# A change to a kernel

A Trainium2 kernel in raw Bass. Each change is traced through the code before it is run; then its result is given, and at the end why.

## The inputs

From the reference program:

~~~python
D_MODEL = 1024
BATCH = 1
SEQ = 512
DEPTH = 2
RW_HEADS = 8
RW_HEAD_DIM = 64
RW_WIDTH = RW_HEADS * RW_HEAD_DIM
RW_DECAY_RANK = 64
RW_ICLR_RANK = 64
RW_GATE_RANK = 128
RW_COLS = 3 * RW_WIDTH + RW_DECAY_RANK + RW_ICLR_RANK + RW_GATE_RANK
RW_GN_EPS = 64e-5
RET_HEADS = 4
RET_QK_DIM = 64
RET_V_DIM = 128
RET_QK_WIDTH = RET_HEADS * RET_QK_DIM
RET_V_WIDTH = RET_HEADS * RET_V_DIM
RET_COLS = 2 * RET_QK_WIDTH + 2 * RET_V_WIDTH
RET_CHUNK = 128
ROPE_BASE = 10000.0
SG_GROUPS = 4
SG_CHUNK = 128
SG_WIDTH = 512
SG_GROUP_DIM = SG_WIDTH // SG_GROUPS
SG_COLS = 2 * SG_WIDTH
N_BRANCH = 3
BRANCH_WIDTH = 512
GATE_COLS = N_BRANCH * D_MODEL
IN_COLS = RW_COLS + RET_COLS + SG_COLS + GATE_COLS
D_FF = 2816
CONV_WIDTH = 3
EPS = 1e-6
DEPTH_2 = 1
MEM_LEN = 256
HEAD_DIM = 64
CONV_CH = D_MODEL // 4
ATTN_HEADS = (3 * D_MODEL // 4) // HEAD_DIM
ATTN_WIDTH = ATTN_HEADS * HEAD_DIM
MIX_WIDTH = CONV_CH + ATTN_WIDTH
IN_WIDTH = 2 * CONV_CH + 3 * ATTN_WIDTH
MEM_HEADS = 4
def setup_inputs(seed=0):
    out = dict(first_inputs(seed))
    for name, value in second_inputs(seed + 1).items():
        if name != "x":
            out[name + "_2"] = value
    return out
def setup_inputs(seed=0):
    import zlib
    import numpy as np
    out = dict(_drawn_inputs(seed))
    spreads = {}
    factors = {'rw_w_up': 8.0,
     'rw_a0': 2.961,
     'rw_k_k': 3.79,
     'rw_k_a': 2.928,
     'rw_lnx_g': 2.936,
     'sg_ln_g': 3.261,
     'sg_ln_b': 5.347,
     'conv_ln_g_2': 3.464,
     'conv_ln_b_2': 4.935,
     'conv_out_g_2': 4.209,
     'xattn_norm_g_2': 8.0,
     'mem_norm_g_2': 8.0,
     'b_group_2': 26.408,
     'b_router_2': 58.08,
     'final_norm_g_2': 7.918,
     'moe_norm_g_2': 8.0}
    for name, (base, spread) in spreads.items():
        noise = np.random.default_rng([zlib.crc32(name.encode()), seed]).standard_normal(out[name].shape)
        drawn = base * np.exp(spread * noise) if base else spread * noise
        out[name] = __import__('jax').numpy.asarray(drawn.astype(out[name].dtype))
    for name, factor in factors.items():
        out[name] = (out[name] * factor).astype(out[name].dtype)
    return out
~~~

## The kernel

This version passes the check below. Parts that the changes do not touch are left out, as marked.

~~~python
from contextlib import ExitStack
import numpy as np
import concourse.bass as bass
from concourse import mybir
F32 = mybir.dt.float32
F32R = mybir.dt.float32r
ALU = mybir.AluOpType
ACT = mybir.ActivationFunctionType
AX = mybir.AxisListType
P = 128
D = 1024
S = 512
KD = D // P
DEPTH = 2
RW_W = 512
RW_T = 14
# ... lines 17 to 65 left out
    return ap.rearrange("p a b -> p (a b)")
class Named:
# ... lines 68 to 73 stand in the diff
    for s in sems["all"]:
        sync.sem_clear(s)
def sem_set(nc, ctx, prefix, names):
    named, every = {}, []
    for n in names.split():
        n, _, k = n.partition("*")
        made = [ctx.enter_context(nc.semaphore(f"{prefix}_{n}{i if k else ''}")) for i in range(int(k or 1))]
        named[n] = made if k else made[0]
        every += made
# ... lines 83 to 95 left out
class FrontWork:
    def __init__(self, nc, T, homes):
        def at(home, skip, name, *shape, dt=F32):
            return over(nc, home + skip * 1024, "front_" + name, *shape, dt=dt)
# ... lines 100 to 102 left out
        scaled = at(runs, 0, "scaled_a", 4, S), at(beta, 0, "scaled_b", 4, S)
        self.early_lo = lambda k: early_lo[k // 4][:, k % 4, :]
        self.scaled = lambda k: scaled[k // 4][:, k % 4, :]
# ... lines 106 to 125 left out
def front_phase(nc, T, f, stale, weights, layer, R, homes, y_ret, y_sg):
    p, nxt = R.p, T.sems["next"]
    jobs, half = 2 * FRONT_CHUNKS, KD // 2
    col = lambda name, j: T.lc[:, LCOLS[name][0] + j:LCOLS[name][0] + j + 1]
    B = FrontWork(nc, T, homes)
    qk, vt, g, u, v = B.qk, B.vt, B.g, y_sg, B.v
    def h_parts(n):
        if Z_JOBS <= n < EARLY_JOBS:
            return (lambda k: B.early_hi[:, k, :]), B.early_lo
        return (lambda k: T.h_hi[:, k, :]), (lambda k: T.h_lo[:, k, :])
# ... lines 136 to 142 stand in the diff
        def raw(c, t):
            s = c % 2
# ... lines 145 to 147 left out
        def split(w, c, t):
            if token_chunk(c):
                return w[:, t, :, :].rearrange("p k c -> p (k c)").rearrange("p (k c) -> p k c", k=half)
            return w[:, t, :, :]
# ... lines 152 to 154 left out
        def _(sync):
# ... lines 156 to 165 left out
            for c in range(2, FRONT_CHUNKS):
                sync.wait_ge(f["w_lo"], 2 * (c - 2) + 2)
                sync.dma_start(T.w[:, c % 2, 0:KD * 256], weights(FRONT_ORDER[c])).then_inc(f["w_full"][c % 2], 16)
# ... lines 169 to 179 left out
            sync.wait_ge(f["masks_loaded"], 16)
        @block.gpsimd
# ... lines 182 to 188 stand in the diff
                pool.wait_ge(f["centred"], m + 1)
                nc.gpsimd.tensor_tensor(v[:, m, :], v[:, m, :], B.rows[:, 0, :], ALU.mult).then_inc(f["scaled"], 1)
                pool.wait_ge(f["scaled"], m + 1)
# ... lines 192 to 204 left out
                    grow((n - 26) // 2)
        @block.tensor
# ... lines 207 to 213 stand in the diff
                    pe.wait_ge(f["early_hi"], KD)
                    pe.wait_ge(f["early_lo"], KD)
                for m in range(4):
# ... lines 217 to 219 left out
                    for lhs, w in ((h_hi, hi), (h_lo, hi), (h_hi, lo)):
                        if w is lo and m == 0:
                            pe.wait_ge(f["w_lo"], n + 1)
                        for k in range(half):
                            mm = nc.tensor.matmul(bank, lhs(half * t + k)[:, m * P:m * P + P], w[:, k, :],
                                                  start=t == 0 and m % 2 == 0 and k == 0 and lhs is h_hi and w is hi,
                                                  stop=t == 1 and m % 2 == 1 and k == half - 1 and w is lo)
                    if t == 1 and m == 1:
                        mm.then_inc(f["half"], 1)
                mm.then_inc(f["done"], 1)
# ... lines 230 to 247 stand in the diff
                pe.wait_ge(f["rotated"], 4)
                for jc in range(4):
# ... lines 250 to 253 left out
            def values(h):
# ... lines 255 to 259 left out
                for jc in range(4):
                    pe.wait_ge(f["decayed"], 4 * h + jc + 1)
                    mm = nc.tensor.matmul(T.ps[6][:, jc * P:S], vt[:, jc, h * P:h * P + P],
                                          B.sc[:, jc, 0:S - jc * P], start=(jc == 0), stop=(jc == 3),
                                          skip_group_check=True)
# ... lines 265 to 327 left out
        def _(act):
            def high(n):
                c, t = n // 2, n % 2
                if c < 2:
                    act.wait_ge(nxt["w_full"][c], 16)
                else:
                    act.wait_ge(f["w_full"][c % 2], 16 * (c // 2))
                nc.scalar.copy(split(w_hi, c, t), raw(c, t)).then_inc(f["w_hi"], 1)
# ... lines 336 to 363 left out
            def square(h):
                act.wait_ge(f["summed"], h + 1)
                nc.scalar.activation(B.ret_tmp[:, 1, :], T.ps[6][:, :], ACT.Square).then_inc(f["squared"], 1)
# ... lines 367 to 371 left out
            def low_rank():
                act.wait_ge(f["shifted"], 2)
                act.wait_ge(nxt["cols"], 16)
# ... lines 375 to 399 left out
            def take_rk(j):
                if j == 0:
# ... lines 402 to 409 stand in the diff
                if n == 8:
                    act.wait_ge(f["early_lo"], KD)
# ... lines 412 to 415 left out
                if n + 2 < jobs:
                    high(n + 2)
# ... lines 418 to 603 left out
def rwkv_chunk_phases(nc, T, pre, rec, R, home, fetch_first):
# ... lines 605 to 629 left out
    for c in range(NCH // 4):
# ... lines 631 to 743 left out
        with nc.Block() as block:
# ... lines 745 to 777 left out
            def _(act):
                for n, B, first, bank in steps:
                    right, u, change, y = T.ps[bank:bank + 4]
                    act.wait_ge(rec["right_done"], n + 1)
                    nc.scalar.copy(flat(Rs[:, :, :]), right[:, 0:PAIRS * C]).then_inc(rec["right_taken"], 1)
# ... lines 783 to 785 left out
                    nc.scalar.copy(R.y[:, :, chunk_tokens(4 * c + n)], y[:, 0:PAIRS * C].rearrange(
                        "p (j t) -> p j t", j=PAIRS)).then_inc(rec["y_taken"], 1)
            @block.vector
            def _(dve):
                for n, B, first, bank in steps:
# ... lines 791 to 798 left out
                                            ALU.mult).then_inc(rec["state_ready"], 1)
RWKV_PRE_SEMS = "turned turned_taken t1_done t1_taken lt_ready bt_ready dve products masked x_ready xt_ready step_done"
# ... lines 801 to 807 stand in the diff
def back_chunk(n):
    if n < OUTS:
# ... lines 810 to 817 left out
def back_fetch(T, sems, layer):
    def fetch(sync, c):
        s, full = c % 2, sems["w_full"][c % 2]
        if c < 12:
            part = pick(T.dram["w_merge"], layer, 4 * BACK_ORDER[c // 4] + c % 4)
            sync.dma_start(T.merge_first[:, :] if c == 0 else T.w[:, s, 0:12 * 256], part).then_inc(full, 16)
# ... lines 824 to 834 left out
class BackWork:
    def __init__(self, nc, home):
        def at(skip, name, *shape, dt=F32):
            return over(nc, home + int(skip * 1024), "back_" + name, *shape, dt=dt)
        self.y_hi, self.y_lo = at(24, "y_hi", 12, S, dt=F32R), at(0, "y_lo", 12, S, dt=F32R)
        self.merged, self.m_lo = at(52, "merged", KD, S), at(52, "m_lo", KD, S, dt=F32R)
        self.sq, self.up, self.rstd = at(70, "sq", PAIRS, S), at(86, "up", RW_W), at(124, "rstd", PAIRS, S)
# ... lines 842 to 848 stand in the diff
    B = BackWork(nc, home)
    xT, h_hi, h_lo = T.xT, T.h_hi, T.h_lo
    y_tiles = {0: slice(8, 12), 1: slice(0, 4), 2: slice(4, 8)}
    halves = (slice(0, S // 2), slice(S // 2, S))
    col = lambda name, j: T.lc[:, LCOLS[name][0] + j:LCOLS[name][0] + j + 1]
    fetch = back_fetch(T, f, layer)
    nxt = T.sems["next"]
    y_rw = R.y
    y = [part[:, k, :] for part in (y_ret, y_sg, y_rw) for k in range(4)]
    def raw(n):
        c = back_chunk(n)
        s = c % 2
        if n < OUTS:
            tile, branch = n // 2, n % 2
            k, cols = slice(KD, 12) if branch else slice(0, KD), slice((tile % 2) * P, (tile % 2) * P + P)
            w = T.w[:, s, 0:12 * 256] if c else T.merge_first
            return w.rearrange("p (k c) -> p k c", k=12)[:, k, cols]
# ... lines 866 to 877 left out
    def split(w, n):
        return w[:, n % 2, 0:depth(n), :]
    with nc.Block() as block:
        @block.sync
        def _(sync):
            clear(sync, stale)
            clear(sync, nxt)
            sync.dma_start(B.up[:, :], R.up()[:, 1, :]).then_inc(f["loaded"], 16)
            fetch(sync, 1)
            sync.wait_ge(f["w_full"][0], 16)
            fetch(sync, 2)
            for c in range(3, BACK_CHUNKS):
                sync.wait_ge(f["w_lo"], BACK_LAST[c - 2] + 1)
                fetch(sync, c)
                if c == 13:
                    sync.wait_ge(f["out_done"], PAIRS)
                    sync.dma_start(B.taps[:, :, :], T.dram["ffn_conv"][ds(layer, 1)].rearrange(
                        "l p j c -> p (l j) c")).then_inc(f["taps_loaded"], 16)
                    sync.dma_start(T.ng2[:, :], pick(T.dram["next_gains"], layer + 1)).then_inc(nxt["gains"], 16)
# ... lines 897 to 912 left out
        def _(pe):
# ... lines 914 to 931 left out
                passes(2 * i, T.ps[bank][:, :], *h_tiles, every, True, True).then_inc(f["done"], 1)
# ... lines 933 to 935 left out
                passes(2 * i + 1, T.ps[bank + 1][:, :], *tiles, every, True, True).then_inc(f["done"], 1)
# ... lines 937 to 953 left out
            def out_tile(m):
# ... lines 955 to 961 left out
                if m == 0:
# ... lines 963 to 966 left out
                    pe.wait_ge(f["w_lo"], n + 1)
# ... lines 968 to 975 left out
                    passes(n, T.ps[4 + m % 2][:, :], *m_tiles, every, True, True).then_inc(f["done"], 1)
            def up_first():
                pe.wait_ge(f["w_hi"], UPS + 1)
                for k in range(KD):
                    pe.wait_ge(f["u_hi"], k + 1)
                    nc.tensor.matmul(T.ps[0][:, :], B.w_hi[:, 0, k, :], h_hi[:, k, :], start=(k == 0), stop=False)
                pe.wait_ge(f["w_lo"], UPS + 1)
                for k in range(KD):
                    nc.tensor.matmul(T.ps[0][:, :], B.w_lo[:, 0, k, :], h_hi[:, k, :], start=False, stop=False)
                for k in range(KD):
                    pe.wait_ge(f["u_lo"], k + 1)
# ... lines 987 to 989 left out
            def up_tile(j, t):
                n = UPS + 2 * j + t
                if t == 0 and j >= 2:
                    pe.wait_ge(f["made"], j - 1)
                pe.wait_ge(f["w_hi"], n + 1)
                passes(n, T.ps[2 * (j % 2) + t][:, :], *h_tiles, every, True, True).then_inc(f["done"], 1)
            def down_part(m, q):
# ... lines 997 to 1000 left out
                if m == 0:
                    pe.wait_ge(f["made"], first_k + nk)
# ... lines 1003 to 1005 left out
            def sum_next(m):
                if m == KD - 2:
                    pe.wait_ge(f["sq_added"], KD - 2 + m)
                    x = B.sq_sum
                else:
                    pe.wait_ge(f["x_squared"], KD + m + 1)
                    x = B.x_sq[:, m % 2, :]
                nc.tensor.matmul(T.ps[6][:, :], T.ones[:, :], x, start=(m == KD - 2),
                                 stop=(m == KD - 1)).then_inc(f["x_summed"], 1)
            means()
            for i in range(24):
# ... lines 1017 to 1023 left out
            pe.wait_ge(f["sq_added"], KD - 2)
            sum_squares(B.sq_sum, True)
            up_first()
            pe.wait_ge(f["x_squared"], KD)
            sum_squares(B.x_sq[:, 1, :], False)
# ... lines 1029 to 1032 left out
            for m in range(KD):
                for q in range(3):
# ... lines 1035 to 1040 stand in the diff
            def high(n):
                if n < BACK_JOBS:
                    c = back_chunk(n)
                    act.wait_ge(f["w_full"][c % 2], back_loaded(c))
                    nc.scalar.copy(split(B.w_hi, n), raw(n)).then_inc(f["w_hi"], 1)
            def high_y(tiles):
                for k in range(tiles.start, tiles.stop):
                    nc.scalar.copy(B.y_hi[:, k, :], y[k]).then_inc(f["y_hi"], 1)
            def squares():
                for j in range(PAIRS):
                    act.wait_ge(f["centred"], j + 1)
                    nc.scalar.activation(B.sq[:, j, :], y_rw[:, j, :], ACT.Square).then_inc(f["squared"], 1)
# ... lines 1053 to 1060 left out
            def high_m(m):
                act.wait_ge(f["added"], 16 + m + 1)
                nc.scalar.copy(B.m_hi[:, m, :], B.merged[:, m, :]).then_inc(f["m_hi"], 1)
            def square_x(m, n):
                act.wait_ge(f["x_added"], n + 1)
                if m >= 2:
                    act.wait_ge(f["sq_added"], (KD - 2) * (n > m) + max(1, m - 2))
                elif n > m:
                    act.wait_ge(f["x_summed"], 2)
                nc.scalar.activation(B.x_sq[:, m % 2, :], xT[:, m, :], ACT.Square).then_inc(f["x_squared"], 1)
            def high_u(m):
                act.wait_ge(f["x_added"], m + 1)
                nc.scalar.activation(h_hi[:, m, :], xT[:, m, :], ACT.Identity, scale=gain[:, m:m + 1]).then_inc(
                    f["u_hi"], 1)
            high(0)
            high(1)
            high_y(y_tiles[1])
            for i in range(24):
                act.wait_ge(f["done"], 2 * i + 1)
                high(2 * i + 2)
# ... lines 1081 to 1086 left out
                high(2 * i + 3)
# ... lines 1088 to 1104 left out
            act.wait_ge(f["taps_loaded"], 16)
            for j in range(FT):
                s = j % 2
                for t in range(2):
                    act.wait_ge(f["done"], UPS + 2 * j + t + 1)
                    high(UPS + 2 * j + t + 2)
                    if t == 0 and j >= 2:
                        act.wait_ge(f["made"], j - 1)
                    act.wait_ge(f["scaled"], 2 * j + t + 1)
                    nc.scalar.activation(B.conv[:, 2 * s + t, :], B.un[:, 2 * s + t, :], ACT.Identity,
                                         bias=B.taps[:, j, 4 * t + 3:4 * t + 4],
                                         scale=B.taps[:, j, 4 * t + 2:4 * t + 3]).then_inc(
                                             (f["gate_taken"], f["val_taken"])[t], 1)
                act.wait_ge(f["conv_done"], j + 1)
                nc.scalar.activation(B.conv[:, 2 * s, :], B.conv[:, 2 * s, :], ACT.Silu).then_inc(f["silu_done"], 1)
            for m in range(KD):
# ... lines 1121 to 1126 stand in the diff
                nc.scalar.activation(h_hi[:, m, :], xT[:, m, :], ACT.Identity, scale=T.ng[:, m:m + 1]).then_inc(
                    f["z_hi"], 1)
                square_x(m, KD + m)
        @block.vector
        def _(dve):
            link = Chain(dve, f["clock"])
            def low_y(tiles, before):
                for n, k in enumerate(range(tiles.start, tiles.stop)):
                    dve.wait_ge(f["y_hi"], before + n + 1)
                    nc.vector.tensor_tensor(B.y_lo[:, k, :], y[k], B.y_hi[:, k, :].bitcast(F32),
                                            ALU.subtract).then_inc(f["y_lo"], 1)
# ... lines 1138 to 1165 left out
            def low_m(m):
                dve.wait_ge(f["m_hi"], m + 1)
                nc.vector.tensor_tensor(B.m_lo[:, m, :], B.merged[:, m, :], B.m_hi[:, m, :].bitcast(F32),
                                        ALU.subtract).then_inc(f["m_lo"], 1)
            def add_x(m, cols):
                nc.vector.tensor_tensor(xT[:, m, cols], xT[:, m, cols], T.ps[4 + m % 2][:, cols], ALU.add).then_inc(
                    f["x_added"], 1)
            def add_square(m, n):
                dve.wait_ge(f["x_squared"], n + 1)
                first = B.x_sq[:, 0, :] if m == 1 else B.sq_sum
                if m > 1:
                    dve.wait_ge(f["sq_added"], m - 1 + (KD - 2) * (n > m))
                nc.vector.tensor_tensor(B.sq_sum, first, B.x_sq[:, m % 2, :], ALU.add).then_inc(f["sq_added"], 1)
            def convolve(j):
                s = j % 2
                for t in range(2):
                    c, u = B.conv[:, 2 * s + t, :], B.un[:, 2 * s + t, :]
                    dve.wait_ge(f["done"], UPS + 2 * j + t + 1)
                    nc.vector.tensor_tensor(u, T.ps[2 * s + t][:, :], B.x_rstd[:, :], ALU.mult).then_inc(f["scaled"], 1)
                    tap = lambda q: B.taps[:, j, 4 * t + q:4 * t + q + 1]
                    dve.wait_ge(f["scaled"], 2 * j + t + 1)
                    dve.wait_ge((f["gate_taken"], f["val_taken"])[t], j + 1)
# ... lines 1188 to 1191 left out
                    if t == 0:
                        st.then_inc(f["conv_done"], 1)
                    else:
                        link(st)
                dve.wait_ge(f["silu_done"], j + 1)
                product, hi, lo = B.conv[:, 2 * s, :], B.made_hi[:, j, :], B.made_lo[:, j, :]
                link(nc.vector.tensor_tensor(product, product, B.conv[:, 2 * s + 1, :], ALU.mult))
                link(nc.vector.tensor_copy(hi, product))
                nc.vector.tensor_tensor(lo, product, hi.bitcast(F32), ALU.subtract).then_inc(f["made"], 1)
# ... lines 1201 to 1215 left out
            for m in range(KD):
                dve.wait_ge(f["done"], OUTS + m + 1)
                add_x(m, every)
                dve.wait_ge(f["u_hi"], m + 1)
                nc.vector.scalar_tensor_tensor(out=h_lo[:, m, :], in0=xT[:, m, :], scalar=gain[:, m:m + 1],
                                               in1=h_hi[:, m, :].bitcast(F32), op0=ALU.mult,
                                               op1=ALU.subtract).then_inc(f["u_lo"], 1)
# ... lines 1223 to 1225 left out
            dve.wait_ge(f["taps_loaded"], 16)
            for j in range(FT):
                convolve(j)
            dve.wait_ge(nxt["gains"], 16)
            nc.vector.tensor_tensor(T.ng[:, :], T.ng2[:, 0:KD], T.ng2[:, KD:2 * KD], ALU.mult).then_inc(
                f["gains_made"], 1)
            dve.wait_ge(f["gains_made"], 1)
            for m in range(KD):
                dve.wait_ge(f["done"], DOWNS + 3 * m + 3)
# ... lines 1235 to 1241 stand in the diff
    for first in range(0, P, 32):
        other = first ^ 32
        sync.dma_start(out[first:first + 32], x[other:other + 32]).then_inc(sem, 16)
# ... lines 1245 to 1249 left out
def next_home(nc):
    return -(-nc.sbuf_base // 32) * 32
def over(nc, home, name, *shape, dt=F32):
    return nc.alloc_sbuf_tensor_at(f"{name}_{nc.next_id()}", [P, *shape], dt, offset=home).ap()
def shared(nc, ctx, dram):
    def sb(name, *shape):
        return ctx.enter_context(nc.sbuf_tensor(name, [P, *shape], F32))
    T = Named()
    T.dram = dram
    T.xT = sb("xT", KD, S)
    T.hT_home = next_home(nc)
    T.hT = sb("hT", KD, S)
    T.w_home = next_home(nc)
    T.w = sb("w", 2, 12 * 256)
    T.ident, T.head_ones, T.ones = sb("ident", P), sb("head_ones", P), sb("ones", P)
    T.lc, T.scalars, T.g2 = sb("layer_cols", NLCOL), sb("scalars", 4), sb("gains2", NGCOL)
    T.ng = sb("next_gain", KD)
    T.eps = lambda e: T.scalars[:, (EPS, GN_EPS, LN_EPS).index(e):][:, 0:1]
    T.half_17ln2 = T.scalars[:, 3:4]
    T.ps = [ctx.enter_context(nc.psum_tensor(f"bank{i}", [P, 512], F32)) for i in range(8)]
    return T
def pick4(dram, i):
    return dram[ds(i, 1)].rearrange("l p a c -> p (l a) c")
def resident_parts(nc, ctx, T):
# ... lines 1274 to 1283 stand in the diff
        def _(sync):
            sync.dma_start(T.ng2[:, :], pick(T.dram["next_gains"], 0)).then_inc(T.sems["next"]["gains"], 16)
            for k in range(KD):
                sync.dma_start(T.xT[:, k, :], T.dram["xT"][:, k, :]).then_inc(sems["x_full"][k], 16)
# ... lines 1288 to 1290 left out
            for dst, src in loads:
                sync.dma_start(dst, src).then_inc(sems["loaded"], 16)
            for s in range(2):
                next_fetch(T, sync, 0, s)
            sync.wait_ge(sems["loaded"], 16 * len(loads))
        @block.gpsimd
        def _(pool):
            nc.gpsimd.memset(T.ones[:, :], 1.0).then_inc(sems["ones_ready"], 1)
            for k in range(1, KD, 2):
                pool.wait_ge(sems["x_full"][k], 16)
                nc.gpsimd.tensor_tensor(sq[:, k, :], T.xT[:, k, :], T.xT[:, k, :], ALU.mult).then_inc(
                    sems["squared_pool"], 1)
        @block.scalar
        def _(act):
            act.wait_ge(sems["gains_made"], 1)
            for k in range(KD):
                act.wait_ge(sems["x_full"][k], 16)
                nc.scalar.activation(T.h_hi[:, k, :], T.xT[:, k, :], ACT.Identity, scale=T.ng[:, k:k + 1]).then_inc(
# ... lines 1309 to 1320 stand in the diff
            nc.vector.tensor_tensor(T.ng[:, :], T.ng2[:, 0:KD], T.ng2[:, KD:2 * KD], ALU.mult).then_inc(
                sems["gains_made"], 1)
            dve.wait_ge(sems["gains_made"], 1)
# ... lines 1324 to 1330 stand in the diff
def layers(nc, ctx, T):
    ss = lambda prefix, names: sem_set(nc, ctx, prefix, names)
    back, start = ss("back", BACK_SEMS), ss("start", START_SEMS)
# ... lines 1334 to 1339 left out
    with nc.Fori(0, DEPTH) as layer:
        gain = lambda name: T.lc[:, LCOLS[name][0]:LCOLS[name][1]]
        w_in = lambda c: pick(d["w_in"], layer, c)
        with ExitStack() as rw:
            homes = []
            def keep(name, *shape):
                homes.append(next_home(nc))
                return rw.enter_context(nc.sbuf_tensor(name, [P, *shape], F32))
# ... lines 1348 to 1352 left out
            rw.enter_context(nc.sbuf_tensor("rw_gap", [P, S - PAIRS * NCH], F32))
# ... lines 1354 to 1364 left out
    T.after_layers = back
# ... lines 1366 to 1389 left out
        def at(skip, name, *shape, dt=F32):
            return over(nc, home + int(skip * 1024), "mid_" + name, *shape, dt=dt)
        self.w_hi, self.w_lo = at(0, "w_hi", 2, KD, P, dt=F32R), at(8, "w_lo", 2, KD, P, dt=F32R)
# ... lines 1393 to 1406 left out
        self.turns, self.x_sq, self.inv = at(44, "turns", S), at(46, "x_sq", 4, S), at(54, "inv", 2)
# ... lines 1408 to 1412 left out
class Routing:
    def __init__(self, nc, T, home):
        E, G = N_EXPERTS, N_GROUPS
        top = [home]
        def at(skip, name, *shape, dt=F32):
            return over(nc, home + int(skip * 1024), "moe_" + name, *shape, dt=dt)
        def then(name, *shape, dt=F32):
            made = over(nc, top[0], "moe_" + name, *shape, dt=dt)
# ... lines 1421 to 1423 left out
        self.h_hi, self.h_lo = at(80, "h_hi", 4, D, dt=F32R), at(96, "h_lo", 4, D, dt=F32R)
        self.xg, self.sq, self.sq_sum = at(112, "xg", 2, S), at(116, "sq", 2, S), at(120, "sq_sum", S)
# ... lines 1426 to 1429 left out
        self.before, self.slots = then("before", P), then("slots", SLOTS)
# ... lines 1431 to 1453 left out
def mid_phase(nc, T, f, stale, home, M, moe):
    B = MidWork(nc, T, home)
# ... lines 1456 to 1458 left out
    xT, half = T.xT, KD // 2
    z_hi, z_lo = T.h_hi, T.h_lo
# ... lines 1461 to 1465 left out
    def raw(n):
        c, t = n // 2, n % 2
        if c in MID_TOKENS:
# ... lines 1469 to 1474 stand in the diff
    def mem_lo(k):
        return B.mem_lo[k // 4][:, k % 4, :]
# ... lines 1477 to 1487 left out
    with nc.Block() as block:
        @block.sync
        def _(sync):
            clear(sync, stale)
            def fetch(c):
                sync.dma_start(T.w[:, c % 2, 0:KD * 256], pick(T.dram["w_mid"], c)).then_inc(f["w_full"][c % 2], 16)
# ... lines 1494 to 1498 left out
            for c in range(2, MID_CHUNKS):
                sync.wait_ge(f["w_lo"], 2 * (c - 2) + 2)
# ... lines 1501 to 1519 left out
            fetch_down(sync, T, moe, M, 0)
# ... lines 1521 to 1527 stand in the diff
                pool.wait_ge(f["sq_ready"], k + 1)
                if k == 0:
                    nc.gpsimd.tensor_copy(M.sq_sum[:, :], M.sq[:, 0, :]).then_inc(f["sq_added"], 1)
                else:
                    pool.wait_ge(f["sq_added"], k)
                    nc.gpsimd.tensor_tensor(M.sq_sum[:, :], M.sq_sum[:, :], M.sq[:, k % 2, :], ALU.add).then_inc(
                        f["sq_added"], 1)
# ... lines 1535 to 1554 left out
        def _(pe):
            def columns(n, bank, hi, lo, ks, start, stop):
                first, last = ks[0], ks[-1]
                for k in ks:
                    nc.tensor.matmul(bank, B.w_hi[:, n % 2, k, :], hi(k), start=start and k == first, stop=False)
                for k in ks:
                    nc.tensor.matmul(bank, B.w_hi[:, n % 2, k, :], lo(k), start=False, stop=False)
                pe.wait_ge(f["w_lo"], n + 1)
                for k in ks:
                    mm = nc.tensor.matmul(bank, B.w_lo[:, n % 2, k, :], hi(k), start=False, stop=stop and k == last)
                return mm
            def feature_job(n, hi, lo, width=S, hook=None, late_hook=None):
# ... lines 1567 to 1597 stand in the diff
                    if t == 0 and o == 0:
                        pe.wait_ge(f["took"][b], c)
                    for lhs, w in ((hi_of, hi), (lo_of, hi), (hi_of, lo)):
                        if w is lo and m == 0:
                            pe.wait_ge(f["w_lo"], n + 1)
                        for k in range(half):
                            mm = nc.tensor.matmul(bank, lhs(half * t + k)[:, m * P:m * P + P], w[:, k, :],
                                                  start=t == 0 and o == 0 and k == 0 and lhs is hi_of and w is hi,
                                                  stop=t == 1 and k == half - 1 and w is lo
                                                  and (o == 1 or tiles == 2))
                mm.then_inc(f["done"], 1)
            def out_job(n):
# ... lines 1610 to 1616 stand in the diff
                    pe.wait_ge(f["conv_hi"], 2)
                    pe.wait_ge(f["conv_lo"], 2)
                    pe.wait_ge(f["swung_act"], 4 * ATT_PAIRS)
                    pe.wait_ge(f["swung_dve"], 4 * ATT_PAIRS)
                columns(n, T.ps[t][:, :], hi, lo, range(2, KD), True, True)
                columns(n, T.ps[2 + t][:, :], hi, lo, range(2), True, True).then_inc(f["done"], 1)
            def sum_x(k):
                pe.wait_ge(f["x_squared"], k + 1)
                nc.tensor.matmul(T.ps[3][:, :], T.ones[:, :], B.x_sq[:, k % 4, :], start=(k == 0),
# ... lines 1626 to 1717 left out
            def cross_scores(h):
                first = 2 + 2 * (h % 2)
# ... lines 1720 to 1724 left out
                for m in range(4):
                    for e in range(2):
                        mm = nc.tensor.matmul(T.ps[first + m // 2][:, (m % 2) * MEM_LEN:(m % 2 + 1) * MEM_LEN],
                                              B.q[:, 2 * h + e, m * P:m * P + P], B.mem_k[:, 2 * h + e, :],
                                              start=(e == 0 and m % 2 == 0), stop=(e == 1 and m % 2 == 1),
                                              skip_group_check=True)
# ... lines 1731 to 1810 left out
                between(n)
            def out_part(n, ks):
# ... lines 1813 to 1819 stand in the diff
            out_part(CROSS_OUT, range(4))
            cross_scores(3)
# ... lines 1822 to 1845 left out
            def turn_logits():
# ... lines 1847 to 1850 left out
                pe.wait_ge(f["sq_added"], last)
# ... lines 1852 to 1868 left out
            def rank():
                pe.wait_ge(f["chosen_ready"], 1)
                pe.wait_ge(f["took"][1], MID_CHUNKS)
                nc.tensor.matmul(T.ps[1][:, 0:4 * E], M.before[:, :], flat(M.chosen[:, :, :]), start=True, stop=False,
                                 skip_group_check=True)
# ... lines 1874 to 1897 left out
        def _(act):
            def high(n):
                if n < MID_JOBS:
                    c = n // 2
                    if c < 2:
                        act.wait_ge(T.sems["next"]["w_full"][c], 16)
                    else:
                        act.wait_ge(f["w_full"][c % 2], 16 * (c // 2))
                    nc.scalar.copy(split(B.w_hi, n), raw(n)).then_inc(f["w_hi"], 1)
# ... lines 1907 to 1951 left out
            def take_swung(g, u):
                for j in (0, 2):
                    act.wait_ge(f["swung"], 8 * g + 4 * u + j + 1)
                    nc.scalar.copy(B.pT[:, u, j, :], T.ps[2 + j][:, :]).then_inc(f["swung_act"], 1)
            def put(g):
                act.wait_ge(f["summed"], g + 1)
                if g < 3:
                    nc.scalar.copy(B.a[:, g, :], T.ps[6][:, :]).then_inc(f["a_kept"], 1)
# ... lines 1960 to 1964 left out
                square = B.sq if g else B.a_sum
                nc.scalar.activation(square[:, :], T.ps[6][:, :], ACT.Square).then_inc(f["a_squared"], 1)
# ... lines 1967 to 1977 left out
            def cross_take(h):
                act.wait_ge(f["x_swung"], 2 * h + 1)
                nc.scalar.copy(B.x_pT[:, h % 2, 0, :], T.ps[6][:, :]).then_inc(f["x_swung_act"], 1)
            def cross_high(h):
                for e in range(2):
                    act.wait_ge(f["x_out"], 2 * h + e + 1)
                    nc.scalar.copy(T.h_hi[:, 2 * h + e, :], T.ps[2 + 2 * (h % 2) + e][:, :]).then_inc(f["o_hi"], 1)
            def weigh_tile(k):
                act.wait_ge(f["took"][k % 2], (CROSS_OUT + k) // 2 + 1)
                if k < last:
# ... lines 1988 to 1990 left out
                    nc.scalar.activation(M.xg[:, k % 2, :], xT[:, k, :], ACT.Identity,
                                         scale=gain("moe_norm_g_2", k)).then_inc(f["xg_ready"], 1)
                if k >= 2:
                    act.wait_ge(f["sq_added"], k - 1)
                nc.scalar.activation(M.sq[:, k % 2, :], xT[:, k, :], ACT.Square).then_inc(f["sq_ready"], 1)
            def high_tile(k):
# ... lines 1997 to 2004 stand in the diff
                act.wait_ge(f["done"], n + 1)
                high(n + 2)
# ... lines 2007 to 2024 left out
                if n == 5:
                    act.wait_ge(f["r_turned"], 1)
                    nc.scalar.copy(B.r_col[:, :], T.ps[5][:, 0:4]).then_inc(f["r_taken"], 1)
# ... lines 2028 to 2031 left out
                if n == 7:
                    act.wait_ge(f["mem_turned"], 1)
                    nc.scalar.copy(B.rm_col[:, :], T.ps[5][:, 0:2]).then_inc(f["mem_taken"], 1)
# ... lines 2035 to 2387 left out
                    dve.sem_inc(f["conv_done"], 1)
# ... lines 2389 to 2425 left out
def experts_phase(nc, T, sems, stale, M, quads, first_quad, first=False):
# ... lines 2427 to 2438 left out
        def in_loop(eng, n, first=0):
# ... lines 2440 to 2541 left out
                pe.wait_ge(sems["x_squared"], k + 1)
# ... lines 2543 to 2557 left out
                pe.wait_ge(sems["made"], g + 1)
# ... lines 2559 to 2620 left out
                                     scale=slot_gate[:, s, 2 * b + 1:2 * b + 2]).then_inc(sems["silu_done"], 1)
# ... lines 2622 to 2659 left out
                                sems["x_squared"], 1)
# ... lines 2661 to 2668 left out
                dve.wait_ge(sems["silu_done"], g + 1)
                nc.vector.scalar_tensor_tensor(out=mid[:, :], in0=up_banks[1][:, :],
                                               scalar=slot_gate[:, s, 2 * b + 1:2 * b + 2], in1=sil[:, :],
                                               op0=ALU.mult, op1=ALU.mult).then_inc(sems["made"], 1)
# ... lines 2673 to 2753 left out
                                               in1=root[:, :], op0=ALU.mult, op1=ALU.mult).then_inc(sems["scaled"], 1)
# ... lines 2755 to 2757 left out
                sync.wait_ge(sems["scaled"], k + 1)
                sync.dma_start(out[:, k, :], T.hT[:, k, :]).then_inc(sems["done"], 16)
            clear(sync, stale)
            sync.wait_ge(sems["done"], 16 * KD)
            clear(sync, sems)
def block_two(nc, T, out):
    stored = T.sems["stored"]
    gain = lambda name: T.g2[:, GCOLS[name][0]:GCOLS[name][1]]
    with ExitStack() as ctx:
        mid, moe = sem_set(nc, ctx, "mid", MID_SEMS), sem_set(nc, ctx, "moe", MOE_SEMS)
        home = next_home(nc)
        ctx.enter_context(nc.sbuf_tensor("mid_rest", [P, 134 * 256 - 64], F32))
# ... lines 2770 to 2788 left out
        T = shared(nc, ctx, dram)
        T.sems = shared_sems(nc, ctx)
# ... lines 2791 to 2833 left out
def layout(a):
# ... lines 2835 to 2849 left out
    first = np.arange(RW_T, RW_T + 20)
    order = np.concatenate([first[:12], [12, 13], first[12:], [4, 0, 5, 1, 6, 2, 7, 3, 8, 9, 10, 11]])
    cols = (order[:, None] * P + np.arange(P)[None, :]).reshape(-1)
# ... lines 2853 to 2895 left out
def kernel(**inputs):
# ... lines 2897 to 2900 left out
    dram = {name[3:]: nc.dram_tensor(name, a.shape, mybir.dt.from_np(a.dtype), kind="ExternalInput").ap()
# ... lines 2902 to 2906 left out
~~~

## The check

Each version is built for the chip and then run in the instruction-level simulator with its race detector on. The run must end, and the outputs must be finite and agree with the reference within bounds. A version can fail by a data race, a semaphore race, a deadlock, NaN or inf, wrong values, a read of memory that it has not written, or a refusal by the build. The simulator fills memory that was never written with NaN and refuses most reads of bytes that still belong to an earlier tile.

## Change 1, to the kernel above

~~~diff
--- before.py
+++ after.py
@@ -68,6 +68,18 @@
     pass
 def next_fetch(T, sync, which, s):
     sync.dma_start(T.w[:, s, 0:KD * 256], pick(T.dram["next_w"], which, s)).then_inc(T.sems["next"]["w_full"][s], 16)
+def next_high(nc, T, act, t):
+    act.wait_ge(T.sems["next"]["w_full"][0], 16)
+    raw = T.w[:, 0, 0:KD * 256].rearrange("p (k c) -> p k c", k=KD)[:, :, t * P:t * P + P]
+    nc.scalar.copy(T.next_hi[:, t, :, :], raw).then_inc(T.sems["next"]["w_hi"], 1)
+NEXT_READY = 7
+def next_products(nc, T, pe, z_hi, z_lo):
+    pe.wait_ge(T.sems["next"]["w_hi"], 1)
+    for parts, ready in ((T.h_hi, z_hi), (T.h_lo, z_lo)):
+        for k in range(NEXT_READY):
+            pe.wait_ge(ready, k + 1)
+            nc.tensor.matmul(T.ps[0][:, :], T.next_hi[:, 0, k, :], parts[:, k, :], start=k == 0 and parts is T.h_hi,
+                             stop=False, skip_group_check=True)
 def next_cols(T, sync, which):
     sync.dma_start(T.lc[:, :], pick(T.dram["layer_cols"], which)).then_inc(T.sems["next"]["cols"], 16)
 def clear(sync, sems):
@@ -136,7 +148,9 @@
     with ExitStack() as ctx:
         def part(name, *shape, dt=F32):
             return ctx.enter_context(nc.sbuf_tensor(f"front_{name}", [P, *shape], dt))
-        w_hi, w_lo = part("w_hi", 2, KD, P, dt=F32R), part("w_lo", 2, KD, P, dt=F32R)
+        assert next_home(nc) == T.next_hi_home
+        part("w_hi_home", 2, KD, P)
+        w_hi, w_lo = T.next_hi, part("w_lo", 2, KD, P, dt=F32R)
         stats, mv, sg_rstd = part("stats", 4, 6), part("mv", 4, 2), part("sg_rstd", 4)
         one_less_ka, mean128 = part("one_less_ka", 4), part("mean128", P)
         block = ctx.enter_context(nc.Block())
@@ -182,7 +196,8 @@
         def _(pool):
             def low(n):
                 c, t = n // 2, n % 2
-                pool.wait_ge(f["w_hi"], n + 1)
+                if n >= 2:
+                    pool.wait_ge(f["w_hi"], n - 1)
                 nc.gpsimd.tensor_tensor(split(w_lo, c, t), raw(c, t), split(w_hi, c, t).bitcast(F32),
                                         ALU.subtract).then_inc(f["w_lo"], 1)
             def scale_tokens(m):
@@ -207,7 +222,8 @@
         def _(pe):
             def tokens_job(n):
                 c, t = n // 2, n % 2
-                pe.wait_ge(f["w_hi"], n + 1)
+                if n >= 2:
+                    pe.wait_ge(f["w_hi"], n - 1)
                 hi, lo = split(w_hi, c, t), split(w_lo, c, t)
                 h_hi, h_lo = h_parts(n)
                 if n == Z_JOBS:
@@ -230,18 +246,23 @@
             def feature_job(n):
                 c, t = n // 2, n % 2
                 pe.wait_ge(f["took"][t], c)
-                pe.wait_ge(f["w_hi"], n + 1)
+                if n >= 2:
+                    pe.wait_ge(f["w_hi"], n - 1)
                 h_hi, h_lo = h_parts(n)
                 if n == EARLY_JOBS:
                     pe.wait_ge(f["copied_hi"], KD)
                     pe.wait_ge(f["copied_lo"], KD)
-                for k in range(KD):
-                    nc.tensor.matmul(T.ps[t][:, :], w_hi[:, t, k, :], h_hi(k), start=(k == 0), stop=False)
-                for k in range(KD):
-                    nc.tensor.matmul(T.ps[t][:, :], w_hi[:, t, k, :], h_lo(k), start=False, stop=False)
+                todo = range(NEXT_READY if n == 0 else 0, KD)
+                for k in todo:
+                    nc.tensor.matmul(T.ps[t][:, :], w_hi[:, t, k, :], h_hi(k), start=(k == 0), stop=False,
+                                     skip_group_check=n == 0)
+                for k in todo:
+                    nc.tensor.matmul(T.ps[t][:, :], w_hi[:, t, k, :], h_lo(k), start=False, stop=False,
+                                     skip_group_check=n == 0)
                 pe.wait_ge(f["w_lo"], n + 1)
                 for k in range(KD):
-                    mm = nc.tensor.matmul(T.ps[t][:, :], w_lo[:, t, k, :], h_hi(k), start=False, stop=(k == KD - 1))
+                    mm = nc.tensor.matmul(T.ps[t][:, :], w_lo[:, t, k, :], h_hi(k), start=False, stop=(k == KD - 1),
+                                          skip_group_check=n == 0)
                 mm.then_inc(f["done"], 1)
             def scores(h):
                 q = slice(64 * (h % 2), 64 * (h % 2) + 64)
@@ -402,8 +423,6 @@
                     act.wait_ge(f["mixed"], SG_GROUPS)
                 act.wait_ge(f["rk_summed"], j + 1)
                 nc.scalar.copy(R.bonus[:, j, :], T.ps[7][:, :]).then_inc(f["rk_taken"], 1)
-            high(0)
-            high(1)
             rsqrt(act, f["r_rooted"], 0, B.r[:, :], T.ps[6][:, :], 1.0 / D, T.eps(EPS))
             for n in range(jobs):
                 c, t = n // 2, n % 2
@@ -801,7 +820,7 @@
 RWKV_REC_SEMS = "right_done right_taken u_done u_taken change_done y_done y_taken state_ready dve"
 BACK_SEMS = ("w_full*2 w_hi w_lo done clock loaded mean_done centred squared var_done rooted gate_done out_done "
              "y_hi y_lo sig_done added m_hi m_lo x_added x_squared sq_added x_summed norm_rooted "
-             "u_hi u_lo scaled taps_loaded gate_taken val_taken conv_done silu_done made gains_made z_hi")
+             "u_hi u_lo scaled taps_loaded gate_taken val_taken conv_done silu_done made gains_made z_hi z_lo")
 BACK_ORDER = (1, 2, 0)
 GATES, OUTS, UPS, DOWNS, BACK_JOBS = 0, 48, 56, 100, 124
 DOWN_PARTS = ((0, 8), (8, 8), (16, FT - 16))
@@ -842,7 +861,7 @@
         self.w_hi, self.w_lo = at(88, "w_hi", 2, KD, P, dt=F32R), at(96, "w_lo", 2, KD, P, dt=F32R)
         self.m_hi, self.sig = at(104, "m_hi", KD, S, dt=F32R), at(120, "sig", 2, S)
         self.made_hi, self.made_lo = at(0, "made_hi", FT, S, dt=F32R), at(44, "made_lo", FT, S, dt=F32R)
-        self.x_rstd, self.un, self.x_sq = at(104, "x_rstd", S), at(106, "un", 4, S), at(120, "x_sq", 2, S)
+        self.x_rstd, self.un, self.x_sq = at(104, "x_rstd", S), at(106, "un", 4, S), at(106, "x_sq", 2, S)
         self.conv, self.taps = at(124, "conv", 4, S), at(132, "taps", FT, 8)
         self.sq_sum = self.conv[:, 0, :]
 def back_phase(nc, T, f, stale, layer, R, y_ret, y_sg, home, gain):
@@ -1035,6 +1054,7 @@
                     down_part(m, q)
                     if m == KD - 1 and q == 0:
                         sum_next(m - 1)
+            next_products(nc, T, pe, f["z_hi"], f["z_lo"])
             sum_next(KD - 1)
         @block.scalar
         def _(act):
@@ -1121,6 +1141,8 @@
                 for q in range(3):
                     act.wait_ge(f["done"], DOWNS + 3 * m + q + 1)
                     high(DOWNS + 3 * m + q + 2)
+                    if m == KD - 1 and q < 2:
+                        next_high(nc, T, act, q)
                 act.wait_ge(f["x_added"], KD + m + 1)
                 if m == 0:
                     act.wait_ge(f["gains_made"], 1)
@@ -1235,7 +1257,8 @@
                 add_x(m, every)
                 dve.wait_ge(f["z_hi"], m + 1)
                 nc.vector.scalar_tensor_tensor(out=h_lo[:, m, :], in0=xT[:, m, :], scalar=T.ng[:, m:m + 1],
-                                               in1=h_hi[:, m, :].bitcast(F32), op0=ALU.mult, op1=ALU.subtract)
+                                               in1=h_hi[:, m, :].bitcast(F32), op0=ALU.mult,
+                                               op1=ALU.subtract).then_inc(f["z_lo"], 1)
                 if 1 <= m <= KD - 2:
                     add_square(m, KD + m)
 def swap_halves(sync, out, x, sem):
@@ -1274,10 +1297,12 @@
     T.h_hi = over(nc, T.hT_home, "h_hi", KD, S, dt=F32R)
     T.h_lo = ctx.enter_context(nc.sbuf_tensor(f"h_lo_{nc.next_id()}", [P, KD, S], F32R))
     T.ng2 = over(nc, next_home(nc) + 133 * 1024, "next_gains", 2 * KD)
+    T.next_hi_home = next_home(nc) + 114 * 1024
+    T.next_hi = over(nc, T.next_hi_home, "next_hi", 2, KD, P, dt=F32R)
 def shared_sems(nc, ctx):
     return {name: sem_set(nc, ctx, name, names) for name, names in (
-        ("stored", "done scaled"), ("next", "w_full*2 cols gains"))}
-START_SEMS = "x_full*8 loaded ones_ready gains_made z_hi squared_act squared_pool"
+        ("stored", "done scaled"), ("next", "w_full*2 cols gains w_hi"))}
+START_SEMS = "x_full*8 loaded ones_ready gains_made z_hi z_lo squared_act squared_pool"
 def start_phase(nc, T, sems):
     with nc.sbuf_tensor([P, KD, S], F32) as sq, nc.Block() as block:
         @block.sync
@@ -1309,12 +1334,15 @@
                     sems["z_hi"], 1)
                 if k % 2 == 0:
                     nc.scalar.activation(sq[:, k, :], T.xT[:, k, :], ACT.Square).then_inc(sems["squared_act"], 1)
+            for t in range(2):
+                next_high(nc, T, act, t)
         @block.tensor
         def _(pe):
             pe.wait_ge(sems["ones_ready"], 1)
             for k in range(KD):
                 pe.wait_ge((sems["squared_act"], sems["squared_pool"])[k % 2], k // 2 + 1)
                 nc.tensor.matmul(T.ps[6][:, :], T.ones[:, :], sq[:, k, :], start=(k == 0), stop=(k == KD - 1))
+            next_products(nc, T, pe, sems["z_hi"], sems["z_lo"])
         @block.vector
         def _(dve):
             dve.wait_ge(T.sems["next"]["gains"], 16)
@@ -1324,7 +1352,8 @@
             for k in range(KD):
                 dve.wait_ge(sems["z_hi"], k + 1)
                 nc.vector.scalar_tensor_tensor(out=T.h_lo[:, k, :], in0=T.xT[:, k, :], scalar=T.ng[:, k:k + 1],
-                                               in1=T.h_hi[:, k, :].bitcast(F32), op0=ALU.mult, op1=ALU.subtract)
+                                               in1=T.h_hi[:, k, :].bitcast(F32), op0=ALU.mult,
+                                               op1=ALU.subtract).then_inc(sems["z_lo"], 1)
 def block_one(nc, T):
     with ExitStack() as ctx:
         layers(nc, ctx, T)
@@ -1469,6 +1498,8 @@
             return T.w[:, c % 2, t * half * 256:(t + 1) * half * 256].rearrange("p (k c) -> p k c", k=half)
         return T.w[:, c % 2, 0:KD * 256].rearrange("p (k c) -> p k c", k=KD)[:, :, t * P:t * P + P]
     def split(w, n):
+        if n < 2 and w is B.w_hi:
+            return T.next_hi[:, n, :, :]
         if n // 2 in MID_TOKENS:
             return w[:, n % 2, :, :].rearrange("p k c -> p (k c)").rearrange("p (k c) -> p k c", k=half)
         return w[:, n % 2, :, :]
@@ -1521,7 +1552,8 @@
         @block.gpsimd
         def _(pool):
             def low(n):
-                pool.wait_ge(f["w_hi"], n + 1)
+                if n >= 2:
+                    pool.wait_ge(f["w_hi"], n - 1)
                 nc.gpsimd.tensor_tensor(split(B.w_lo, n), raw(n), split(B.w_hi, n).bitcast(F32),
                                         ALU.subtract).then_inc(f["w_lo"], 1)
             def add_tile(k):
@@ -1567,31 +1599,34 @@
                 c, t = n // 2, n % 2
                 bank = T.ps[t][:, 0:width]
                 pe.wait_ge(f["took"][t], c)
-                pe.wait_ge(f["w_hi"], n + 1)
-                for k in range(KD):
+                if n >= 2:
+                    pe.wait_ge(f["w_hi"], n - 1)
+                w, todo = split(B.w_hi, n), range(NEXT_READY if n == 0 else 0, KD)
+                for k in todo:
                     if n == MEM_K and k == 0:
                         pe.wait_ge(f["mem_hi"], KD)
                     if n == CROSS:
                         pe.wait_ge(f["zx_hi"], k + 1)
-                    nc.tensor.matmul(bank, B.w_hi[:, t, k, :], hi(k), start=(k == 0), stop=False)
+                    nc.tensor.matmul(bank, w[:, k, :], hi(k), start=(k == 0), stop=False, skip_group_check=n == 0)
                 if hook is not None:
                     hook()
-                for k in range(KD):
+                for k in todo:
                     if n == MEM_K and k == 0:
                         pe.wait_ge(f["mem_lo"], KD)
                     if n == CROSS:
                         pe.wait_ge(f["zx_lo"], k + 1)
-                    nc.tensor.matmul(bank, B.w_hi[:, t, k, :], lo(k), start=False, stop=False)
+                    nc.tensor.matmul(bank, w[:, k, :], lo(k), start=False, stop=False, skip_group_check=n == 0)
                 if late_hook is not None:
                     late_hook()
                 pe.wait_ge(f["w_lo"], n + 1)
                 for k in range(KD):
-                    mm = nc.tensor.matmul(bank, B.w_lo[:, t, k, :], hi(k), start=False, stop=(k == KD - 1))
+                    mm = nc.tensor.matmul(bank, B.w_lo[:, t, k, :], hi(k), start=False, stop=(k == KD - 1),
+                                          skip_group_check=n == 0)
                 mm.then_inc(f["done"], 1)
             def tokens_job(n, tiles, hi_of, lo_of):
                 c, t = n // 2, n % 2
                 hi, lo = split(B.w_hi, n), split(B.w_lo, n)
-                pe.wait_ge(f["w_hi"], n + 1)
+                pe.wait_ge(f["w_hi"], n - 1)
                 for m in range(tiles):
                     b, o = (m // 2, m % 2) if tiles == 4 else (m, 0)
                     bank = T.ps[b][:, o * 256:o * 256 + 256]
@@ -1610,7 +1645,7 @@
                 t = n % 2
                 hi, lo = (lambda k: T.h_hi[:, k, :]), (lambda k: T.h_lo[:, k, :])
                 pe.wait_ge(f["took"][t], n // 2)
-                pe.wait_ge(f["w_hi"], n + 1)
+                pe.wait_ge(f["w_hi"], n - 1)
                 if n == OUT_2:
                     pe.wait_ge(f["a_hi"], ATT_PAIRS)
                     pe.wait_ge(f["a_lo"], ATT_PAIRS)
@@ -1813,7 +1848,7 @@
                 c, t = n // 2, n % 2
                 if ks[0] == 0:
                     pe.wait_ge(f["took"][t], c)
-                    pe.wait_ge(f["w_hi"], n + 1)
+                    pe.wait_ge(f["w_hi"], n - 1)
                 pe.wait_ge(f["o_hi"], ks[-1] + 1)
                 pe.wait_ge(f["o_lo"], ks[-1] + 1)
                 return columns(n, T.ps[t][:, :], *o, ks, ks[0] == 0, ks[-1] == KD - 1)
@@ -1997,8 +2032,6 @@
                 act.wait_ge(f["tile_turned"], k + 1)
                 nc.scalar.copy(M.tile(M.h_hi, k), T.ps[2 + k % 3][:, :].rearrange("p (m c) -> p m c", m=4)).then_inc(
                     f["tile_hi"], 1)
-            high(0)
-            high(1)
             square_x(0)
             square_x(1)
             for n in range(MID_JOBS):
~~~

### Trace

1. The hunks, in order.
   - `next_high` copies `T.w[:, 0]` into `T.next_hi[:, t]` and increments next `w_hi`. `next_products` puts k = 0..6 into `T.ps[0]` with start and no stop.
   - Front phase: `w_hi` becomes `T.next_hi`, held by `part("w_hi_home")`. Waits on `f["w_hi"]` fall to n - 1 and vanish for n < 2. Feature job 0 starts at k = 7. `high(0)` and `high(1)` go.
   - `BACK_SEMS` gains `z_lo`.
   - `BackWork.x_sq` moves from offset 120 to 106 KiB.
   - Back phase: PE runs `next_products` before `sum_next(KD - 1)`. ScalarE runs `next_high` at m = 7, q = 0 and 1. VectorE increments `z_lo`.
   - Residents: `T.next_hi` at base + 114 KiB, semaphore next `w_hi`, `START_SEMS` gains `z_lo`.
   - Start phase: the same two helpers and `z_lo`.
   - Mid phase: `split` returns `T.next_hi` for n < 2. Waits become n - 1, and `high(0)`, `high(1)` go.

2. Helper sizes. `next_hi` is 2 * 8 * 128 * 4 = 8192 bytes, so 114 to 122 KiB. Its F32R dtype and [P, 8, 128] slices match the stationary operands used before. ScalarE writes `[:, t]` from fp32 SBUF, which is legal for that engine. The first reader, `next_products`, waits next `w_hi` >= 1, which is the t = 0 copy, and reads index 0 only.

3. Front counts. Does job n still see its weights? The loop issues `high(n + 2)` at trip n, so `high(2)` gives `f["w_hi"]` = 1, and job 2 waits for 2 - 1 = 1. Job 3 waits for 2, which `high(3)` gives. The last job, 2 * FRONT_CHUNKS - 1, waits for jobs - 2, exactly the number of copies made. For n < 2 both copies were issued in the preceding Block, whose end separates the phases. The counts agree.

4. PSUM group over the phase edge. `next_products` starts bank 0 at k = 0 of `h_hi` and adds 7 hi and 7 lo products. Job 0 adds k = 7 hi and lo, since `start=(k == 0)` is false at k = 7, then 8 low-weight products, stopping at k = 7. The sum has all 24 terms. Can something overwrite bank 0 in the back phase meanwhile? `up_tile` uses banks `2 * (j % 2) + t`, and VectorE takes each before `made`. `add_x` reads `T.ps[4 + m % 2]`, so the down and out tiles are in banks 4 and 5, and the sums are in 6. Bank 0 is free in the tail by the printed lines. Early uses of bank 0 in the front and mid phases are partly in lines left out.

5. Waiting order in the back tail. PE waits `z_hi` 7 and `z_lo` 7 before `sum_next(7)`. `z_hi` reaches 7 after tile m = 6, which needs `done` DOWNS + 21, already issued by PE. `next_high(0)` waits `done` DOWNS + 22, also earlier on PE. None of these needs `sum_next(7)`, so no cycle appears. The `w_full[0]` fetch in the back phase stands in lines left out.

6. The start phase has the same form: ScalarE copies after eight `z_hi` increments, PE waits for them, and VectorE supplies `z_lo`. `sq` is summed in bank 6, apart from bank 0. No fault appears.

7. Now `x_sq`. Its shape is 2 * 512 * 4 = 4096 bytes, so 106 to 110 KiB. Neighbours from the same `home`: `x_rstd` 104 to 106, `un` 106 to 114, `m_hi` 104 + 8 * 2 = 104 to 120, `sig` 120 to 124. The old place shared bytes with `sig` alone. The new one shares bytes with `un[:, 0:2]` and with `m_hi[:, 1]` (106 to 108) and `m_hi[:, 2]` (108 to 110).

8. Is the overlap with `un` harmful? In the down stage, `square_x(m, KD + m)` waits `x_added` 9 or more, which follows `done` of a down tile, which follows all `made` increments. `made` j follows the convolution of j, whose readers of `un` on ScalarE are `gate_taken` and `val_taken`, waited for by VectorE. In the other direction, the up stage writes `un` after `x_rstd`, which follows the sums of `x_sq`. This overlap closes on both sides.

9. Is the overlap with `m_hi` harmful in the out stage? The contraction needs all eight `m_hi` tiles for every output tile, jobs 48 to 55; jobs 49 to 55 run `passes(n, T.ps[4 + m % 2][:, :], *m_tiles, every, True, True)`. `high_m` writes `m_hi` once for each m, before job 48 can finish. After job 48, VectorE waits `done` OUTS + 1, runs `add_x(0)`, and `x_added` is 1. `square_x(0, 0)` then waits `act.wait_ge(f["x_added"], 1)`; m = 0 takes neither further branch. Its write to `B.x_sq[:, 0, :]` lands on `m_hi[:, 1, :]`. Job 49 is then running on PE and reads that tile, as jobs 50 to 55 still will.

10. Does another wait hold the square back until job 55 is done? The call stands in ScalarE lines left out. The printed waits of `square_x` ask only for `x_added` n + 1 and, for m >= 2, `sq_added` of max(1, m - 2). Such waits fit a tile-by-tile schedule, as does the down loop, which calls `square_x(m, KD + m)` per tile. `high_u(m)` must certainly run per tile, because VectorE waits `u_hi` m + 1 before its next `add_x`. For m = 1 the write falls on `m_hi[:, 2]` with only `x_added` 2 waited for. Only a separate loop after all eight tiles would close this, and nothing printed shows one. The Trainium skill's overview says that engines run in parallel and are ordered only by semaphores, so PE's read and ScalarE's write stand unordered.

11. `next_hi` in the tail shares 114 to 120 with `m_hi`, dead by then, and 120 to 122 with `sig`, dead too. `un` ends at 114, so the edge is clean. The mid waits n - 1 match copies from `high(2)` onward.

12. Weighing: the handover of weights and bank 0 holds in every printed count. The moved `x_sq` puts ScalarE's squares on live `m_hi` tiles while PE still reads them for output tiles 1 to 7. Wrong values would follow, but the detector should meet the unordered write and read first. The forecast is a data race in the back phase; the remaining doubt is the unprinted place of the `square_x` call.

Verdict before the run: it fails with a data race (chance of passing: 12 in 100).

### Result

The version failed with a data race.

~~~text
RaceCondition: Single-core race (core 0)
WRITE(back_x_sq_4788_4789) without proper synchronization with prior op READ(back_m_hi_4776_4777) which is PE instruction #3602, but this WRITE is only synchronized with PE instructions through #3584.
Prior Instruction I-6478 :  PE Matmult out=[dt.float32@bank5_set:[[512, 128], [1, 512]]] in=[dt.float32r@back_m_hi_4776_4777_set+512:[[4096, 128], [1, 512]], dt.float32r@back_w_lo_4774_4775_set+1152:[[2048, 128], [1, 128]]] start_tensor_calc=False stop_tensor_calc=False tile_size=(128, 128) tile_position=(0, 0) 
Current Instruction I-8704 : ACT Activation wait:S[back_x_added]>=1 out=[dt.float32@back_x_sq_4788_4789_set:[[1024, 128], [1, 512]]] in=[dt.float32@xT_set:[[4096, 128], [1, 512]], 0, 1, 0] func=ActivationFunctionType.Square  update:S[back_x_squared]++1
~~~

## Trying a fix

Step 9 found this: WRITE back_x_sq in I-8704, after back_x_added >= 1, meets the READ of back_m_hi at +512 in PE #3602. PE is ordered only through #3584. `x_sq` needs 4 KiB clear of `m_hi`, `sq_sum` and `T.next_hi`; of the `BackWork` buffers, 128 to 132 shares only `rstd` and `conv[:, 2:4]`.

~~~diff
--- before.py
+++ after.py
@@ -862,5 +862,5 @@
         self.m_hi, self.sig = at(104, "m_hi", KD, S, dt=F32R), at(120, "sig", 2, S)
         self.made_hi, self.made_lo = at(0, "made_hi", FT, S, dt=F32R), at(44, "made_lo", FT, S, dt=F32R)
-        self.x_rstd, self.un, self.x_sq = at(104, "x_rstd", S), at(106, "un", 4, S), at(106, "x_sq", 2, S)
+        self.x_rstd, self.un, self.x_sq = at(104, "x_rstd", S), at(106, "un", 4, S), at(128, "x_sq", 2, S)
         self.conv, self.taps = at(124, "conv", 4, S), at(132, "taps", FT, 8)
         self.sq_sum = self.conv[:, 0, :]
~~~

In the out stage `rstd` is likely dead, just as `sq_sum` at 124 already assumes. The first write of `conv[:, 2]` follows `x_rstd`, hence likely both sums of the squares. In the down stage every square follows a `done` that needed `made` 22, so `conv` is dead. The taps start at 132, where `x_sq` ends. The remaining risk is a second fault that this race hid, chiefly `T.next_hi` or bank 0 against left-out lines of the mid phase. Chance of passing: 82 in 100.

The patched version passed the check.

The run confirms the move to 128 KiB: the race is gone and no second fault showed, though the patched version was not run on a chip. It cures the fault by separating the bytes and adds no wait, so the overlap of squares with out tiles and the whole handover stay. That `rstd` is dead by then was a guess at left-out lines. A wait for the last out tile's `done`, put in front of each first-round square, would not be a simple substitute. With a square called per tile, ScalarE would stop there before the next `high_u(m)`; VectorE waits for that `u_hi` before it can go on to later `add_x` calls, and those free the two banks that the out tiles share. That could end in a deadlock unless the calls were moved as well.

## Why change 1 failed

The deciding rule, from the Trainium skill's overview, is that engines run in parallel and only semaphores order them. A tile placed by offset brings no order of its own.

In the kernel before the change `x_sq` stood at 120 KiB, on `sig` alone, so PE's reads of `m_hi` needed no wait against the squares.

A chip would be harmed too: output tiles 1 to 7 all read `m_hi[:, 1]`, so overwritten values could enter the sums (not run).

The trace in hindsight. Step 9 decided it, and it holds. Step 10's doubt, whether the unprinted `square_x` call comes per tile, is settled: the write was reached before PE's reads of the out stage were ordered. Steps 4, 5, 8 and 10 rested partly on left-out lines. The patched version keeps the `next_hi` handover, the n - 1 waits and bank 0 carried over the phase edge, so the simulator accepts those; the chip was not run.

To carry over. When a scratch buffer is moved by hand offset and is used in two rounds, compare its new byte range with every buffer alive in each round. For each overlap, find the semaphore, explicit drain or phase end that puts the later buffer's first write after the last use of the earlier one, in both directions where the two take turns.
